# A change to a kernel

A Trainium2 kernel in raw Bass. Each change is traced through the code before it is run; then its result is given, and at the end why.

## The inputs

From the reference program:

~~~python
D_MODEL = 2048
BATCH = 1
SEQ = 256
DEPTH = 1
CTX_LEN = 256
GRID_W = 64
MLA_HEADS = 8
QK_NOPE_DIM = 128
QK_ROPE_DIM = 64
V_HEAD_DIM = 128
Q_LORA_RANK = 512
KV_LORA_RANK = 256
MLA_WIDTH = MLA_HEADS * V_HEAD_DIM
ATTN_SCALE = (QK_NOPE_DIM + QK_ROPE_DIM) ** -0.5
ROPE_BASE = 10000.0
Q_BLOCK = 128
CONV_WIDTH = D_MODEL - MLA_WIDTH
CONV_K = 3
Q_END = Q_LORA_RANK
KV_END = Q_END + KV_LORA_RANK
KR_END = KV_END + QK_ROPE_DIM
IN_COLS = KR_END + 3 * CONV_WIDTH
N_EXPERTS = 32
N_EXPERT_GROUPS = 4
TOPK_GROUPS = 2
TOP_K = 4
EXPERT_FF = 256
SHARED_FF = 512
ROUTED_SCALE = 2.5
N_MOD = 6
NORM_EPS = 1e-6
kernel_name = "hybrid_mla_shortconv_moe_dit_block"
_drawn_inputs = setup_inputs
def setup_inputs(seed: int = 0) -> dict:
    key = jax.random.key(seed)
    ks = jax.random.split(key, 26)
    f32 = jnp.float32
    def nrm(k, shape, s):
        return jax.random.normal(k, shape, f32) * s
    def gain(k, shape):
        return 1.0 + 0.02 * jax.random.normal(k, shape, f32)
    d = D_MODEL
    return {
        "x": nrm(ks[0], (BATCH, SEQ, d), 1.0),
        "c": nrm(ks[1], (BATCH, d), 1.0),
        "ctx": nrm(ks[2], (BATCH, CTX_LEN, d), 1.0),
        "c_ctx": nrm(ks[3], (d,), 1.0),
        "w_mod": nrm(ks[4], (DEPTH, d, N_MOD * d), 0.5 * d ** -0.5),
        "b_mod": nrm(ks[5], (DEPTH, N_MOD * d), 0.02),
        "attn_norm": gain(ks[6], (DEPTH, d)),
        "w_in": nrm(ks[7], (DEPTH, d, IN_COLS), d ** -0.5),
        "q_a_norm": gain(ks[8], (DEPTH, Q_LORA_RANK)),
        "w_q_b": nrm(ks[9], (DEPTH, Q_LORA_RANK, MLA_HEADS * (QK_NOPE_DIM + QK_ROPE_DIM)), Q_LORA_RANK ** -0.5),
        "kv_a_norm": gain(ks[10], (DEPTH, KV_LORA_RANK)),
        "w_kv_b": nrm(ks[11], (DEPTH, KV_LORA_RANK, MLA_HEADS * (QK_NOPE_DIM + V_HEAD_DIM)), KV_LORA_RANK ** -0.5),
        "conv_w": nrm(ks[12], (DEPTH, CONV_K, CONV_WIDTH), CONV_K ** -0.5),
        "o_norm_mla": gain(ks[13], (DEPTH, MLA_WIDTH)),
        "o_norm_conv": gain(ks[14], (DEPTH, CONV_WIDTH)),
        "w_out": nrm(ks[15], (DEPTH, d, d), d ** -0.5),
        "ffn_norm": gain(ks[16], (DEPTH, d)),
        "w_router": nrm(ks[17], (DEPTH, d, N_EXPERTS), d ** -0.5),
        "router_bias": nrm(ks[18], (DEPTH, N_EXPERTS), 0.01),
        "w_exp_gate": nrm(ks[19], (DEPTH, N_EXPERTS, d, EXPERT_FF), d ** -0.5),
        "w_exp_up": nrm(ks[20], (DEPTH, N_EXPERTS, d, EXPERT_FF), d ** -0.5),
        "w_exp_down": nrm(ks[21], (DEPTH, N_EXPERTS, EXPERT_FF, d), EXPERT_FF ** -0.5),
        "w_sh_gate": nrm(ks[22], (DEPTH, d, SHARED_FF), d ** -0.5),
        "w_sh_up": nrm(ks[23], (DEPTH, d, SHARED_FF), d ** -0.5),
        "w_sh_down": nrm(ks[24], (DEPTH, SHARED_FF, d), SHARED_FF ** -0.5),
        "final_norm": gain(ks[25], (d,)),
    }
def setup_inputs(seed=0):
    import zlib
    import numpy as np
    out = dict(_drawn_inputs(seed))
    spreads = {}
    factors = {'attn_norm': 3.251,
     'q_a_norm': 7.341,
     'o_norm_mla': 3.425,
     'o_norm_conv': 3.056,
     'final_norm': 2.717}
    for name, (base, spread) in spreads.items():
        noise = np.random.default_rng([zlib.crc32(name.encode()), seed]).standard_normal(out[name].shape)
        drawn = base * np.exp(spread * noise) if base else spread * noise
        out[name] = __import__('jax').numpy.asarray(drawn.astype(out[name].dtype))
    for name, factor in factors.items():
        out[name] = (out[name] * factor).astype(out[name].dtype)
    return out
~~~

## The kernel

This version passes the check below. Parts that the changes do not touch are left out, as marked.

~~~python
from contextlib import ExitStack
import numpy as np
import concourse.bass as bass
from concourse import mybir
from concourse.alu_op_type import AluOpType as ALU
ACT = mybir.ActivationFunctionType
AX = mybir.AxisListType
F32 = mybir.dt.float32
BF16 = mybir.dt.bfloat16
I32 = mybir.dt.int32
P = 128
D = 2048
T = 256
KC = D // P
HEADS, NOPE, ROPE, VD = 8, 128, 64, 128
QL, KVL = 512, 256
CW = D - HEADS * VD
KR0 = QL + KVL
CONV0 = KR0 + ROPE
NE, NG, FF = 32, 4, 256
EPS = 1e-6
# ... lines 22 to 27 left out
C_ID, C_ONE, C_ROTQ, C_DUP, C_ROTK = 0, 128, 256, 384, 512
# ... lines 29 to 41 left out
PLACE = [2 * s + h for s in (0, 1, 2, 3, 0, 1, 2, 3, 0, 1, 4, 2, 3, 0, 1, 4, 2, 3, 0, 5) for h in range(2)]
# ... lines 43 to 55 left out
V_AN, V_QN, V_KN, V_CW, V_OM, V_OC, V_FN = 0, 16, 20, 22, 46, 54, 62
NVEC = 78
# ... lines 58 to 65 left out
        for half in range(2):
# ... lines 67 to 89 left out
def block_kernel(nc, x, c, ctx_in, c_ctx, w_mod, b_mod, attn_norm, w_in, q_a_norm, w_q_b, kv_a_norm, w_kv_b,
                 conv_w, o_norm_mla, o_norm_conv, w_out, ffn_norm, w_router, router_bias,
                 w_exp_gate, w_exp_up, w_exp_down, w_sh_gate, w_sh_up, w_sh_down, final_norm, consts, out):
    with ExitStack() as stack:
        def sb(name, shape, dt=F32):
            return stack.enter_context(nc.sbuf_tensor(name, shape, dt))
        def sem(name):
            return stack.enter_context(nc.semaphore(name))
# ... lines 98 to 104 left out
        part = sb("part", [P, 2, 512])
        modT = sb("modT", [P, 96, 2])
        csT = sb("csT", [P, KC, 32])
# ... lines 108 to 112 left out
        vrow, brow = vbrow[:, 0:P], vbrow[:, P:2 * P]
        crow = sb("crow", [P, P])
        csil = sb("csil", [32, P])
        vecT = sb("vecT", [P, NVEC])
        bT = sb("bT", [P, 96])
        bT2 = sb("bT2", [P, 2 * KC])
        fnT = sb("fnT", [P, KC])
        amul = sb("amul", [P, KC, 2])
        amul2 = sb("amul2", [P, KC])
        stat = sb("stat", [P, 16])
# ... lines 123 to 131 left out
        tiny = sb("tiny", [P, 160])
# ... lines 133 to 136 left out
        xs = slot[4].rearrange("p (t d) -> p t d", t=2)
# ... lines 138 to 146 left out
        def unit(n):
            at = PLACE[n]
# ... lines 149 to 155 left out
        WI = KR0 + ROPE
        WI_SEM = (2, 1, 0, 5)
        wiq = [slot[s][:, 0:4 * WI].rearrange("p (k n) -> p k n", k=4) for s in WI_SEM]
        early = [buf.rearrange("p (k n) -> p k n", k=4) for buf in
# ... lines 160 to 179 left out
        nT = nreg[:, :].rearrange("p (c t) -> p c t", c=KC)
# ... lines 181 to 201 left out
        yparts.append([yes[:, 3072:3584], yes[:, 3584:4096],
                       csT[:, :, :].rearrange("p c n -> p (c n)").bitcast(BF16)[:, 0:512]])
# ... lines 204 to 207 left out
        homes += [conv[:, 1280:1536], cst[:, C_ROTQ:C_ROTQ + 256], csT[:, 0:8, :].rearrange("p c n -> p (c n)"), yspare[:, :], vbrow[:, :],
                  rtmp[:, 0:256]]
        yfirst = [[homes[3 * n + a].bitcast(BF16) for a in range(3)] for n in range(4)]
        yrest = [part[:, 0, :], part[:, 1, :]]
        slot_weight = tiny[:, 123:124]
# ... lines 213 to 216 left out
        ident, ones = cst[:, C_ID:C_ID + P], cst[:, C_ONE:C_ONE + P]
        cosT, sinT = cst[:, C_COS:C_COS + T], cst[:, C_SIN:C_SIN + T]
        sum4 = cst[:, C_SUM4:C_SUM4 + 32]
        before, iota = cst[:, C_TRI:C_TRI + P], cst[:, C_COS:C_COS + IOTA]
        low = cst[:, C_LOW:C_LOW + NG * NG].rearrange("p (a b) -> p a b", a=NG)
        tie, block_of, expert_of = cst[:, C_TIE:C_TIE + NE], cst[:, C_BLK:C_BLK + 4], cst[:, C_EXP:C_EXP + 1]
        ps = stack.enter_context(nc.psum_tensor("ps", [P, 8, 512], F32))
        LAT_BANKS, CTX_BANKS = (0, 2, 4), (1, 3, 5)
# ... lines 225 to 229 left out
        hsum = tiny[:, 140:148].rearrange("p (t n) -> p t n", t=2)
        finsum = tiny[:, 148:156].rearrange("p (t n) -> p t n", t=2)
        negmax, rowsum, rowmax, inverse = (tiny[:, 32:36], tiny[:, 36:40], tiny[:, 40:44], tiny[:, 44:48])
        small_in, x_in, ctx_ld, router_in, gain_in = (sem("small_in"), sem("x_in"), sem("ctx_ld"), sem("router_in"),
                                                      sem("gain_in"))
        w_full = [sem(f"w_full{s}") for s in range(6)]
# ... lines 236 to 242 stand in the diff
        shift_ready, shift_full, shift_out, nT_shift = (sem("shift_ready"), sem("shift_full"), sem("shift_out"),
                                                        sem("nT_shift"))
        xT_lat, xT_ctx = sem("xT_lat"), sem("xT_ctx")
        squares, xs_ready, amul_ready, xT_full, nT_lat, nT_ctx = (sem("squares"), sem("xs_ready"), sem("amul_ready"),
                                                                  sem("xT_full"), sem("nT_lat"), sem("nT_ctx"))
# ... lines 248 to 284 left out
        mean_sq, root, mean_wide, root_wide = sem("mean_sq"), sem("root"), sem("mean_wide"), sem("root_wide")
# ... lines 286 to 288 left out
        wm = w_mod[0].rearrange("(c p) n -> p c n", p=P)
        wi = w_in[0].rearrange("(c p) n -> p c n", p=P)
# ... lines 291 to 297 left out
        su = w_sh_up[0].rearrange("(q p j) n -> p q j n", q=4, j=4)
        sd = w_sh_down[0].rearrange("(c p) n -> p c n", p=P)
        def k_of(s, k):
            return slot[s].rearrange("p (k n) -> p k n", k=k)
        def by_row(v, n):
# ... lines 303 to 309 stand in the diff
        W_OUT = [(n, half) for n in range(4) for half in (1, 0)]
        USES = 7
        WO_USE = [((2, 0, 1)[j % 3], USES + j // 3 + 1) for j in range(len(W_OUT))]
        ATT_GROUP, OUT_GROUP = 16, 20
        ACC_STEPS = (5, 5, 5, 5, 4, 4, 4, 0)
        SUM_IN = {4: 17, 7: 18}
        OUT_SUM_AT = {1: 19, 2: 20, 3: 21, }
# ... lines 317 to 319 left out
        def _(sp):
            sp.dma_start(xres[:, :, :], x[0].rearrange("(t p) d -> p t d", p=P)).then_inc(x_in, 16)
            sp.dma_start(cst[:, :], consts[:, 0:NCONST]).then_inc(cst_in, 16)
            sp.dma_start(crow[0:KC, :], c.rearrange("b (c p) -> (b c) p", p=P)).then_inc(small_in, 16)
            sp.dma_start(crow[KC:2 * KC, :], c_ctx.rearrange("(c p) -> c p", p=P)).then_inc(small_in, 16)
            for at, src in ((V_AN, attn_norm[0]), (V_QN, q_a_norm[0]), (V_KN, kv_a_norm[0]), (V_OM, o_norm_mla[0]),
                            (V_OC, o_norm_conv[0]), (V_FN, ffn_norm[0])):
                n = src.shape[0] // P
                sp.dma_start(vrow[at:at + n, :], src.rearrange("(c p) -> c p", p=P)).then_inc(small_in, 16)
# ... lines 329 to 344 stand in the diff
            def wait_used(j):
                n, q = 2 + j // 4, j % 4
                if q == 3:
                    sp.wait_ge(mod_rows, n + 1)
                else:
                    sp.wait_ge(m_used, 3 * (n - 2) + q + 1)
            def load_early(n):
                for q in range(4):
# ... lines 353 to 355 left out
                    elif j >= 5:
                        sp.wait_ge(mod_rows, 2)
                    elif j == 1:
                        sp.wait_ge(xT_full, KC)
                    sp.dma_start(early[j % 7], mod_block(MOD_ORDER[n], 4 * q, 4)).then_inc(unit_in[j % 7], 16)
            def load_group(n, g, slots_, freed=None):
                for q in range(4):
                    if freed:
                        freed(n, q)
                    sp.dma_start(slots_[q], wm[:, 4 * q:4 * q + 4, bass.ds(g * 512, 512)]).then_inc(m_full[q], 16)
            def freed_by_pe(n, q):
                wait_used((22, 23, 17, 18)[q])
# ... lines 368 to 379 stand in the diff
                sp.dma_start(k_of(s, KC), wi[:, :, bass.ds(col + i * 256, 256)]).then_inc(w_full[s], 16)
            sp.wait_ge(mod_rows, 7)
            load_conv(0, 0, CONV0 + CW)
            load_group(8, 12, mslot, freed_by_pe)
# ... lines 384 to 396 left out
            for at, src in ((bT2[:, 0:KC], b_mod[0, 3 * D:4 * D]), (bT2[:, KC:2 * KC], b_mod[0, 4 * D:5 * D]),
                            (fnT[:, :], ffn_norm[0])):
                sp.dma_start(at.rearrange("p (q j) -> p q j", q=4), src.rearrange("(q p j) -> p q j", q=4, j=4))\
                  .then_inc(cols_in, 16)
            for s in range(2):
                sp.wait_ge(conv_full, 20 + 2 * s)
                sp.dma_start(slot[s][:, 0:3072].rearrange("p (k n) -> p k n", k=4), wq[:, :, 768 * s:768 * s + 768])\
                  .then_inc(w_full[s], 16)
            sp.wait_ge(conv_full, 24)
            sp.dma_start(k_of(2, 2), wkv).then_inc(w_full[2], 16)
            sp.dma_start(wr[:, :, :].rearrange("p (q j) n -> p q (j n)", q=4),
                         w_router[0].rearrange("(q p j) n -> p q (j n)", q=4, j=4)).then_inc(router_in, 16)
            sp.dma_start(rb[:, :], router_bias.to_broadcast([P, NE])).then_inc(router_in, 16)
            def load_out(j):
                (n, half), (s, use) = W_OUT[j], WO_USE[j]
                if j >= 3:
                    sp.wait_ge(wo_full if j % 2 == 0 else wo_half, (j - 3) // 2 + 1)
                sp.dma_start(k_of(s, 8), wo[:, 8 * half:8 * half + 8, 512 * n:512 * n + 512]).then_inc(w_full[s], 16)
            sp.wait_ge(conv_full, 24)
            sp.dma_start(gaB, b_mod[:, 2 * D:3 * D].to_broadcast([P, D])).then_inc(bias_in, 16)
# ... lines 417 to 420 left out
            sp.dma_start(gfB, b_mod[:, 5 * D:6 * D].to_broadcast([P, D])).then_inc(bias_in, 16)
# ... lines 422 to 439 left out
            def load_shared_up(i, src, half):
                s = SH_UP[i][0]
                for q in range(4):
                    sp.dma_start(slot[s][:, 1024 * q:1024 * q + 1024].rearrange("p (j n) -> p j n", j=4),
                                 src[:, q, :, 256 * half:256 * half + 256]).then_inc(w_full[s], 16)
# ... lines 445 to 515 left out
            sp.dma_start(gainB, final_norm.rearrange("(a d) -> a d", a=1).to_broadcast([P, D])).then_inc(gain_in, 16)
            for half in range(2):
                for t, done in ((0, fin_dve), (1, fin_act)):
                    sp.wait_ge(done, 2 * half + 2)
# ... lines 520 to 524 left out
        def _(pool):
            nc.gpsimd.memset(csT[:, :, :], 0.0).then_inc(zeroed, 1)
            nc.gpsimd.memset(upad[:, :, :], 0.0).then_inc(zeroed, 1)
            nc.gpsimd.memset(yspare[:, :], 0.0).then_inc(zeroed, 1)
            nc.gpsimd.memset(tiny[:, 16:30], 0.0).then_inc(zeroed, 1)
            roots = [0]
            def power(v):
                roots[0] += 1
                pool.wait_ge(mean_sq, roots[0])
                nc.gpsimd.tensor_tensor(v, v, cst[:, C_HALF:C_HALF + 1].to_broadcast(list(v.shape)), ALU.pow)\
                    .then_inc(root, 1)
            pool.wait_ge(cst_in, 16)
            power(tiny[:, 8:10])
            power(tiny[:, 10:12])
# ... lines 539 to 556 left out
            power(stat[:, 10:12])
# ... lines 558 to 560 left out
                nc.gpsimd.tensor_tensor(gained[:, 512 * n:512 * n + 512], xres[:, 1, 512 * n:512 * n + 512],
                                        gainB[:, 512 * n:512 * n + 512], ALU.mult).then_inc(fin_gain, 1)
            power(stat[:, 14:16])
        @block.tensor
        def _(pe):
# ... lines 566 to 579 stand in the diff
            def mod_sum(n):
                pe.wait_ge(acc_done, 16 * (n - 8) + 16)
                pe.wait_ge(modT_done, n)
            def mod_sum_cols(n, b):
                mod_sum(n)
                for j in range(4):
                    ins = mm(ps[:, 5, j:j + 1], sorted_part[:, b, 128 * j:128 * j + 128], ones[:, 0:1], True, True)
                ins.then_inc(mod_cols, 1)
            def mod_sum_wide(n):
                mod_sum(n)
                mm(ps[:, 5, :], ones, part[:, n % 2, :], True, True).then_inc(mod_cols, 1)
            def last_sums():
                for n in (22, 23):
                    pe.wait_ge(acc_done, 16 * (n - 8) + 16)
                    mm(ps[:, n - 16, :], ones, part[:, n % 2, :], True, True).then_inc(mod_cols, 1)
            def group_rows(n, bank):
                for k in range(KC):
                    q = k // 4
                    j = 4 * (n - 2) + q
                    if k % 4 == 0:
                        pe.wait_ge(unit_in[j % 7], 16 * (j // 7 + 1 + (j % 7 >= 5)))
                    ins = mm(ps[32 * (k % 4):32 * (k % 4) + 32, bank, :], csT[:, k, :], early[j % 7][:, k % 4, :],
# ... lines 602 to 620 stand in the diff
                        pe.wait_ge(done, j - 2)
                    for k in (2 * j, 2 * j + 1):
                        for t in range(2):
                            at = T * (k % 2) + 128 * t
                            ins = nc.tensor.transpose(ps[:, banks[j % 3], at:at + 128], rows[:, t, 128 * k:128 * k + 128],
# ... lines 626 to 675 stand in the diff
                kv_set(s, 0)
                mod_cols_of(2 * s, 0, 7)
                step_group(2 * s + 1)
                rotary_set(s)
                mod_cols_of(2 * s + 1, 1, 7)
                kv_set(s, 1)
            def shift_products():
                pe.wait_ge(shift_ready, LATE)
                pe.wait_ge(q_sq, 4)
                for bank, at, end in ((2, 0, QL), (3, QL, WI)):
                    for k in range(4 * LATE):
                        ins = mm(ps[32 * (k % 4):32 * (k % 4) + 32, bank, 0:end - at], shift_cols[:, k, :],
                                 wiq[k // 4][:, k % 4, at:end], k < 4, k >= 4 * LATE - 4)
                    ins.then_inc(shift_full, 1)
            def bias_columns():
# ... lines 691 to 693 left out
                mm(ps[0:64, 7, 396:398], shift_rows[:, KR0:WI], sum4[:, 0:2], True, True).then_inc(shift_full, 1)
# ... lines 695 to 703 left out
            def first_conv(ks):
                w = k_of(0, KC)
                for n, k in enumerate(ks):
                    if k < 4 * LATE:
                        pe.wait_ge(nT_shift, k + 1)
                    ins = mm(ps[:, BANKS_C[0], 0:T], w[:, k, 0:128], nT[:, k, 0:T], k == 4 * LATE, k == 4 * LATE - 1)
                if ks[-1] == 4 * LATE - 1:
                    ins.then_inc(conv_full, 1)
            def conv_blocks(i, s, banks, ms=(0, 1)):
                pe.wait_ge(w_full[s], 16 * i + 16 * 3)
                w = k_of(s, KC)
                for m in ms:
                    for k in range(KC):
                        ins = mm(ps[:, banks[m], 0:T], w[:, k, 128 * m:128 * m + 128], nT[:, k, 0:T],
                                 k == 0, k == KC - 1)
                    ins.then_inc(conv_full, 1)
            pe.wait_ge(w_full[0], 16 * 3)
# ... lines 721 to 735 left out
            with pe.Fori(1, 4) as i:
                conv_blocks(i, 0, BANKS_C, (0,))
                pe.wait_ge(modT_done, 2 * i + 8)
# ... lines 739 to 761 left out
            for s in range(2):
                w = slot[s][:, 0:3072].rearrange("p (k h n) -> p k h n", k=4, h=4)
                pe.wait_ge(w_full[s], 16 * USES)
# ... lines 765 to 775 left out
            pe.wait_ge(w_full[2], 16 * USES)
            pe.wait_ge(modT_done, 16)
# ... lines 778 to 835 left out
            for (n, half), (s, use) in zip(W_OUT, WO_USE):
                pe.wait_ge(w_full[s], 16 * use)
# ... lines 838 to 858 left out
                ins.then_inc(wo_full if half == 0 else wo_half, 1)
# ... lines 860 to 866 left out
            pe.wait_ge(modT_done, 22)
# ... lines 868 to 905 left out
            def shared_up(i, m, ks=range(KC)):
                s, use = SH_UP[2 * i + m // 2]
                if ks[0] == 0:
                    if m % 2 == 0:
                        pe.wait_ge(w_full[s], 16 * (use + 3))
# ... lines 911 to 924 left out
            nc.tensor.transpose(ps[:, 6, 0:128], vrow[:, :], ident).then_inc(sort_full, 1)
# ... lines 926 to 1099 left out
        def _(sc):
            def copy(o, i_):
                return nc.scalar.activation(o, i_, ACT.Copy)
            sc.wait_ge(x_in, 16)
            for t in range(2):
                nc.scalar.activation(nreg[:, 2048 * t:2048 * t + 2048], xres[:, t, :], ACT.Square,
                                     accum_out=stat[:, t:t + 1]).then_inc(squares, 1)
# ... lines 1107 to 1113 stand in the diff
                nc.scalar.activation(squared[:, 2048 * t:2048 * t + 2048], ctxs[:, t, :], ACT.Square,
                                     accum_out=stat[:, t + 2:t + 3]).then_inc(squares, 1)
            def rows_out(n, bank, b, first):
                sc.wait_ge(mod_rows, n + 1)
                if not first:
                    sc.wait_ge(mod_cols, n - 1)
# ... lines 1120 to 1136 stand in the diff
                        ins = nc.scalar.activation(nT[:, k, T:2 * T], nT[:, k, T:2 * T], ACT.Identity, bias=modT[:, k, 1:2],
                                                   scale=amul[:, k, 1:2])
                    ins.then_inc(nT_ctx, 1)
            for m in range(4):
                sc.wait_ge(q_full, m + 1)
                copy(q_raw[:, m, :], ps[:, m, 0:T]).then_inc(q_sq, 1)
            for n in (6, 7):
                rows_out(n, 7, n % 2, False)
            for n in range(2):
                sc.wait_ge(shift_full, n + 1)
                at, end, bank = ((0, QL, 2), (QL, WI, 3))[n]
                copy(shift_rows[:, at:end], ps[:, bank, 0:end - at]).then_inc(shift_out, 1)
# ... lines 1149 to 1173 left out
            with sc.Fori(0, 4) as i:
                sc.wait_ge(modT_done, 2 * i + 8)
                for m in range(2):
                    sc.wait_ge(conv_full, 6 * i + m + 1)
                    copy(gcs[:, m, :], ps[:, BANKS_C[m], 0:T]).then_inc(gc_out, 1)
            for j in range(0, 28, 2):
# ... lines 1180 to 1195 left out
                copy(dst, src).then_inc(proj_act, 1)
# ... lines 1197 to 1250 left out
            sc.wait_ge(root, 3)
            sc.wait_ge(mods_ready, 1)
            for n in range(3):
                nc.scalar.activation(by_row(xh[:, 1, 512 * n:512 * n + 512], 128), by_col(xres[:, 1, 512 * n:512 * n + 512]),
                                     ACT.Identity, scale=stat[:, 11:12]).then_inc(xh_act, 1)
# ... lines 1256 to 1264 left out
            copy(part[:, 0, 0:T], ps[:, 4, 0:T]).then_inc(rt_copied, 1)
# ... lines 1266 to 1268 left out
            for t in range(2):
                copy(parts[0][:, t, :], xh[:, t, :]).then_inc(split_act, 1)
            def shared_silu(n):
                sc.wait_ge(sh_gate, n + 1)
                nc.scalar.activation(shS[n], ps[:, n if n < 2 else 2 + n, 0:T], ACT.Silu).then_inc(sh_silu, 1)
            shared_silu(0)
            for t in range(2):
                sc.wait_ge(split_ready, t + 1)
                copy(parts[1][:, t, :], xh[:, t, :]).then_inc(split_act, 1)
# ... lines 1278 to 1285 left out
            def pair_pass(t, ahead=True, first=False, over=False):
# ... lines 1287 to 1291 left out
                nc.scalar.activation(act[:, 0, :], ps[:, 2, 0:FF], ACT.Silu).then_inc(silu_done, 1)
# ... lines 1293 to 1295 left out
                copy(actT[:, :, :].rearrange("p k s -> p (k s)"), ps[:, 3, 256:512]).then_inc(actT_out, 1)
                if ahead:
                    tokens_out(t + 1, 0)
                for n in range(4 if ahead or over else 0):
                    sc.wait_ge(y_gate, 4 * t + (n + 1))
                    copy(yparts_of(t)[n][0], ygate[:, n % 2, :]).then_inc(y_high, 1)
                    sc.wait_ge(y_rest, 4 * t + (n - 3 if over else n + 1))
                    copy(yparts_of(t)[n][1], yrest[n % 2]).then_inc(y_mid, 1)
# ... lines 1304 to 1353 left out
            sc.wait_ge(root, 4)
            for n in range(4):
                sc.wait_ge(fin_gain, n + 1)
                nc.scalar.activation(xres[:, 1, 512 * n:512 * n + 512], gained[:, 512 * n:512 * n + 512], ACT.Identity,
                                     scale=stat[:, 15:16]).then_inc(fin_act, 1)
        @block.vector
        def _(ve):
            V = nc.vector
            steps = [0]
            def link(ins):
                steps[0] += 1
                ins.then_inc(v_step, 1)
                ve.wait_ge(v_step, steps[0])
            roots = [0]
            wide = [0]
            def mean_square_wide(o, i_, n):
                V.tensor_scalar(o, i_, 1.0 / n, EPS, ALU.mult, ALU.add).then_inc(mean_wide, 1)
# ... lines 1371 to 1377 left out
            def rsqrt(o, i_, n):
                V.tensor_scalar(o, i_, 1.0 / n, EPS, ALU.mult, ALU.add).then_inc(mean_sq, 1)
                roots[0] += 1
                ve.wait_ge(root, roots[0])
            ve.wait_ge(squares, 2)
# ... lines 1383 to 1394 stand in the diff
                                ps[:, bank, :].rearrange("p (c q r) -> p c r q", c=4, q=4)[:, :, 0:2, :], AX.X, ALU.add)\
                    .then_inc(modT_done, 1)
            def accumulate(n, b, slots_=mslot, quarters=range(4), ks=range(4), by_feature=False):
                acc = part[:, b, :]
                for q in quarters:
                    if q == ks[0] == 0:
                        ve.wait_ge(mod_cols, n - 1)
                    if ks[0] == 0:
                        ve.wait_ge(m_full[q], 16 * (n - 7))
                    for k in ks:
                        w, scale = slots_[q][:, k, :], csT[:, 4 * q + k, 0:1]
# ... lines 1406 to 1416 left out
            def sum_out(n, g):
                ve.wait_ge(mod_cols, n + 1)
                V.tensor_copy(modT[:, bass.ds(4 * g, 4), 0:1], ps[:, 5, 0:4].unsqueeze(2)).then_inc(modT_done, 1)
            def gate_out(n, bank=5):
                gate, m = (gaB, n - ATT_GROUP) if n < OUT_GROUP else (gfB, n - OUT_GROUP)
                chunk = gate[:, 512 * m:512 * m + 512]
# ... lines 1423 to 1436 stand in the diff
                at = 4 * MOD_ORDER[n]
                link(V.tensor_tensor(modT[:, at:at + 4, :], modT[:, at:at + 4, :],
                                     bT[:, at:at + 4].unsqueeze(2).to_broadcast([P, 4, 2]), ALU.add))
                return V.scalar_tensor_tensor(out=amul[:, at - 16:at - 12, :], in0=modT[:, at:at + 4, :], scalar=1.0,
                                              in1=vecT[:, V_AN + at - 16:V_AN + at - 12].unsqueeze(2).to_broadcast([P, 4, 2]),
                                              op0=ALU.add, op1=ALU.mult)
            def shift_of(n, out_):
                cols_out(n, MOD_ORDER[n], 7)
# ... lines 1445 to 1458 stand in the diff
                    else:
                        ins = V.tensor_scalar(nT[:, k, 0:T], nT[:, k, 0:T], amul[:, k, 0:1], modT[:, k, 0:1], ALU.mult, ALU.add)
                    ins.then_inc(nT_lat, 1)
            for s in range(LATE):
                shift_of(6 + s, shift_cols[:, 4 * s:4 * s + 4, 0:2]).then_inc(shift_ready, 1)
                ve.wait_ge(shift_ready, s + 1)
                ve.wait_ge(mod_rows, 2 * s + 3)
                for k in range(4 * s, 4 * s + 4):
                    V.tensor_scalar(nT[:, k, 0:T], nT[:, k, 0:T], shift_cols[:, k, 0:1], None, ALU.add).then_inc(nT_shift, 1)
            accumulate(8, 0, by_feature=True)
            ve.wait_ge(shift_full, 3)
            V.tensor_copy(tiny[:, 16:28], ps[:, 7, 384:396])
            V.tensor_copy(tiny[0:64, 28:30], ps[0:64, 7, 396:398]).then_inc(shift_ready, 1)
            ve.wait_ge(shift_ready, LATE + 1)
            for m in range(4):
                ve.wait_ge(q_sq, m + 1)
                V.tensor_scalar(qaT[:, m, :], q_raw[:, m, :], in_bias[:, m, 0:1], vecT[:, V_QN + m:V_QN + m + 1], ALU.add, ALU.mult)\
                    .then_inc(q_out, 1)
            def kv_gain(m):
                ve.wait_ge(kv_sq, m + 1)
                for v in range(2):
                    ins = V.tensor_scalar(kvT[:, m, T * v:T * v + T], ps[:, 4 + m, T * v:T * v + T], in_bias[:, 4 + m, v:v + 1],
                                          vecT[:, V_KN + m:V_KN + m + 1], ALU.add, ALU.mult)
# ... lines 1482 to 1487 left out
            mean_square_wide(rowq, ps[:, 7, 0:T], QL)
# ... lines 1489 to 1538 left out
            ve.wait_ge(modT_done, 16)
# ... lines 1540 to 1618 left out
            ve.wait_ge(modT_done, ATT_GROUP + 3)
            for n in range(4):
                for g in ((19, 20), (21,), (22,), (23,))[n]:
                    accumulate(g, g % 2)
                if n == 3:
                    ve.wait_ge(modT_done, OUT_GROUP)
# ... lines 1625 to 1634 left out
            V.tensor_scalar(stat[:, 10:12], stat[:, 8:10], 1.0 / D, EPS, ALU.mult, ALU.add).then_inc(mean_sq, 1)
            roots[0] += 1
            ve.wait_ge(root, roots[0])
            ve.wait_ge(mods_ready, 1)
            for n in range(4):
                V.tensor_scalar(by_row(xh[:, 0, 512 * n:512 * n + 512], 128), by_col(xres[:, 0, 512 * n:512 * n + 512]),
                                stat[:, 10:11], None, ALU.mult).then_inc(xh_ready, 1)
# ... lines 1642 to 1725 left out
            V.tensor_scalar(sums[:, NE:2 * NE], blocks[:, 0:NE], tiny[:, 120:121], None, ALU.mult).then_inc(sort_in, 1)
# ... lines 1727 to 1787 left out
            def pair_pass(t, ahead, last=False, over=False, second=False):
# ... lines 1789 to 1791 left out
                V.tensor_reduce(slot_weight, ps[:, 3, 0:256], AX.X, ALU.add).then_inc(weight_ready, 1)
# ... lines 1793 to 1869 left out
            ve.wait_ge(modT_done, 24)
# ... lines 1871 to 1927 left out
~~~

## The check

Each version is built for the chip and then run in the instruction-level simulator with its race detector on. The run must end, and the outputs must be finite and agree with the reference within bounds. A version can fail by a data race, a semaphore race, a deadlock, NaN or inf, wrong values, a read of memory that it has not written, or a refusal by the build. The simulator fills memory that was never written with NaN and refuses most reads of bytes that still belong to an earlier tile.

## Change 1, to the kernel above

~~~diff
--- before.py
+++ after.py
@@ -236,7 +236,7 @@
         m_full = [sem(f"m_full{s}") for s in range(4)]
         m_used = sem("m_used")
         cst_in = sem("cst_in")
-        zeroed, silu_c, small_T, small_done = sem("zeroed"), sem("silu_c"), sem("small_T"), sem("small_done")
+        zeroed, first_act, first_pe, first_dve = sem("zeroed"), sem("first_act"), sem("first_pe"), sem("first_dve")
         mod_rows, part_full, mod_cols, modT_done = (sem("mod_rows"), sem("part_full"), sem("mod_cols"),
                                                     sem("modT_done"))
         ctxs_ready = sem("ctxs_ready")
@@ -303,7 +303,6 @@
             return v.rearrange("p (j c) -> p j c", c=n)
         def by_col(v):
             return v.rearrange("p (c j) -> p j c", j=4)
-        FIRST = 0
         MOD_ORDER = [4, 5, 6, 2, 7, 3, 0, 1]
         SETS = 4
         LATE = 2
@@ -329,16 +328,15 @@
             sp.dma_start(vrow[V_CW:V_CW + 24, :], conv_w[0].rearrange("k (c p) -> (k c) p", p=P)).then_inc(small_in, 16)
             sp.dma_start(brow[0:96, :], b_mod[0].rearrange("(c p) -> c p", p=P)).then_inc(small_in, 16)
             sp.dma_start(ctxs, ctx_in[0].rearrange("(t p) d -> p t d", p=P)).then_inc(ctx_ld, 16)
-            def load_in(s):
-                for half in range(2 if s == 0 else 1):
-                    ks = slice(2 * half, 2 * half + 2) if s == 0 else slice(0, 4)
-                    sp.dma_start(wiq[s][:, ks, :], wi[:, 4 * s + ks.start:4 * s + ks.stop, 0:WI])\
-                      .then_inc(w_full[WI_SEM[s]], 16)
+            def load_in(s, ks):
+                sp.dma_start(wiq[s][:, ks, :], wi[:, 4 * s + ks.start:4 * s + ks.stop, 0:WI]).then_inc(w_full[3 if s == 0 and ks.start == 2 else WI_SEM[s]], 16)
             def mod_block(g, k, n):
                 return wm[:, k:k + n, g * 512:g * 512 + 512]
-            for s in range(2):
-                sp.dma_start(k_of(s, 8), mod_block(MOD_ORDER[0], 8 * s, 8)).then_inc(w_full[s], 16)
-            load_in(0)
+            for h in range(2):
+                at = MOD_ORDER[0] * 512 + 256 * h
+                sp.dma_start(k_of(h, KC), wm[:, :, at:at + 256]).then_inc(w_full[h], 16)
+                for ks in (slice(2, 4),) if h else (slice(0, 1), slice(1, 2)):
+                    load_in(0, ks)
             sp.dma_start(k_of(5, 8), mod_block(MOD_ORDER[1], 0, 8)).then_inc(w_full[5], 16)
             for q in (2, 3):
                 sp.dma_start(early[q + 3], mod_block(MOD_ORDER[1], 4 * q, 4)).then_inc(unit_in[q + 3], 16)
@@ -368,12 +366,12 @@
             def freed_by_dve(n, q):
                 sp.wait_ge(acc_done, 16 * (n - 9) + (4 * q + 4))
             sp.wait_ge(mod_rows, 1)
-            load_in(1)
+            load_in(1, slice(0, 4))
             load_early(2)
-            load_in(2)
+            load_in(2, slice(0, 4))
             load_early(3)
             load_early(4)
-            load_in(3)
+            load_in(3, slice(0, 4))
             for n in (5, 6, 7):
                 load_early(n)
             def load_conv(i, s, col):
@@ -566,14 +564,14 @@
             def mm(o, l, r, start, stop):
                 return nc.tensor.matmul(o, l, r, start=start, stop=stop)
             pe.wait_ge(cst_in, 16)
-            pe.wait_ge(silu_c, 1)
-            nc.tensor.transpose(ps[:, 7, 0:32], csil[:, :], ident[0:32, 0:32])
-            nc.tensor.transpose(ps[:, 7, 64:64 + NVEC], vrow[0:NVEC, :], ident[0:NVEC, 0:NVEC])
-            nc.tensor.transpose(ps[:, 7, 256:352], brow[0:96, :], ident[0:96, 0:96]).then_inc(small_T, 1)
+            def small_columns():
+                pe.wait_ge(first_act, 1)
+                nc.tensor.transpose(ps[:, 7, 0:32], csil[:, :], ident[0:32, 0:32])
+                nc.tensor.transpose(ps[:, 7, 64:64 + NVEC], vrow[0:NVEC, :], ident[0:NVEC, 0:NVEC])
+                nc.tensor.transpose(ps[:, 7, 256:352], brow[0:96, :], ident[0:96, 0:96]).then_inc(first_pe, 1)
             def mod_cols_of(n, b, bank=5):
                 pe.wait_ge(part_full, n + 1)
-                if n is not FIRST:
-                    pe.wait_ge(modT_done, n)
+                pe.wait_ge(modT_done, n)
                 for j in range(4):
                     ins = nc.tensor.transpose(ps[:, bank, 128 * j:128 * j + 128], part[:, b, 128 * j:128 * j + 128], ident)
                 ins.then_inc(mod_cols, 1)
@@ -602,19 +600,26 @@
                              k < 4, k >= 12)
                     if k % 4 == 3:
                         ins.then_inc(m_used if q < 3 else mod_rows, 1)
-            def first_rows(n, k):
-                s = k // 8 if n == 0 else 5
-                if n and k >= 8:
-                    if k % 4 == 0:
+            def half_rows(h):
+                pe.wait_ge(w_full[h], 16)
+                for k in range(KC):
+                    ins = mm(ps[32 * (k % 4):32 * (k % 4) + 32, 7, 256 * h:256 * h + 256], csT[:, k, :], k_of(h, KC)[:, k, :],
+                             k < 4, k >= 12)
+                ins.then_inc(mod_rows if h else first_pe, 1)
+            def half_cols(h):
+                pe.wait_ge(part_full if h else first_act, 2 - h)
+                for j in (2 * h, 2 * h + 1):
+                    ins = nc.tensor.transpose(ps[:, 7, 128 * j:128 * j + 128], part[:, 0, 128 * j:128 * j + 128], ident)
+                ins.then_inc(mod_cols if h else first_pe, 1)
+            def second_rows():
+                for k in range(KC):
+                    if k == 0:
+                        pe.wait_ge(w_full[5], 16)
+                    elif k in (8, 12):
                         pe.wait_ge(unit_in[k // 4 + 3], 16)
-                    w = early[k // 4 + 3][:, k % 4, :]
-                else:
-                    if k % 8 == 0:
-                        pe.wait_ge(w_full[s], 16)
-                    w = k_of(s, 8)[:, k % 8, :]
-                ins = mm(ps[32 * (k % 4):32 * (k % 4) + 32, 7, :], csT[:, k, :], w, k < 4, k >= 12)
-                if k == KC - 1:
-                    ins.then_inc(mod_rows, 1)
+                    w = k_of(5, 8)[:, k, :] if k < 8 else early[k // 4 + 3][:, k % 4, :]
+                    ins = mm(ps[32 * (k % 4):32 * (k % 4) + 32, 7, :], csT[:, k, :], w, k < 4, k >= 12)
+                ins.then_inc(mod_rows, 1)
             def rows_T(rows, done, banks, js):
                 for j in js:
                     if j >= 3:
@@ -626,50 +631,61 @@
                                                       ident)
                     ins.then_inc(xT_full, 1)
             pe.wait_ge(xs_ready, 2)
-            rows_T(xs, xT_lat, LAT_BANKS, range(KC // 2))
-            pe.wait_ge(small_done, 1)
-            for k in range(KC):
-                first_rows(0, k)
+            rows_T(xs, xT_lat, LAT_BANKS, range(4))
+            small_columns()
+            rows_T(xs, xT_lat, LAT_BANKS, range(4, KC // 2))
+            pe.wait_ge(first_dve, 1)
+            half_rows(0)
             pe.wait_ge(ctxs_ready, 2)
             pe.wait_ge(xT_lat, KC // 2)
             rows_T(ctxs, xT_ctx, CTX_BANKS, range(3))
-            mod_cols_of(FIRST, 0, 7)
+            half_cols(0)
             rows_T(ctxs, xT_ctx, CTX_BANKS, range(3, KC // 2))
-            def query_set(s, ms):
-                pe.wait_ge(nT_lat, 4 * s + 4)
-                pe.wait_ge(w_full[WI_SEM[s]], 16 * 2)
+            def query_set(s, ms, ks=range(4)):
+                pe.wait_ge(nT_lat, 4 * s + ks[-1] + 1)
+                if s == 0:
+                    pe.wait_ge(w_full[3 if ks[0] else 2], 16 if ks[0] else 32)
+                else:
+                    pe.wait_ge(w_full[WI_SEM[s]], 16 * 2)
                 for m in ms:
-                    for k in range(4 * s, 4 * s + 4):
-                        ins = mm(ps[:, m, 0:T], wiq[s][:, k % 4, 128 * m:128 * m + 128], nT[:, k, 0:T],
-                                 k == 0, k == KC - 1)
+                    for k in ks:
+                        ins = mm(ps[:, m, 0:T], wiq[s][:, k, 128 * m:128 * m + 128], nT[:, 4 * s + k, 0:T],
+                                 4 * s + k == 0, 4 * s + k == KC - 1)
                     if s == SETS - 1:
                         ins.then_inc(q_full, 1)
-            def rotary_set(s):
-                for k in range(4 * s, 4 * s + 4):
+            def rotary_set(s, ks=range(4)):
+                pe.wait_ge(nT_ctx, 4 * s + ks[-1] + 1)
+                for k in ks:
                     r = 64 * (k % 2)
-                    ins = mm(ps[r:r + 64, 6, :], wiq[s][:, k % 4, KR0:WI], nT[:, k, :], k < 2, k >= 14)
+                    ins = mm(ps[r:r + 64, 6, :], wiq[s][:, k, KR0:WI], nT[:, 4 * s + k, :], 4 * s + k < 2, 4 * s + k >= 14)
                 if s == SETS - 1:
                     ins.then_inc(kr_full, 1)
-            def kv_set(s, m):
-                pe.wait_ge(nT_ctx, 4 * s + 4)
-                for k in range(4 * s, 4 * s + 4):
-                    ins = mm(ps[:, 4 + m, :], wiq[s][:, k % 4, QL + 128 * m:QL + 128 * m + 128], nT[:, k, :],
-                             k == 0, k == KC - 1)
+            def kv_set(s, m, ks=range(4)):
+                pe.wait_ge(nT_ctx, 4 * s + ks[-1] + 1)
+                for k in ks:
+                    ins = mm(ps[:, 4 + m, :], wiq[s][:, k, QL + 128 * m:QL + 128 * m + 128], nT[:, 4 * s + k, :],
+                             4 * s + k == 0, 4 * s + k == KC - 1)
                 if s == SETS - 1:
                     ins.then_inc(kv_full, 1)
             def step_group(n):
                 pe.wait_ge(modT_done, n)
                 group_rows(n, 7)
-            query_set(0, (0, 2))
+            query_set(0, (0, 2), (0, 1))
             pe.wait_ge(xT_ctx, KC // 2)
-            query_set(0, (1, 3))
+            query_set(0, (1, 3), (0, 1))
+            pe.wait_ge(first_dve, 2)
+            half_rows(1)
+            rotary_set(0, (0, 1))
+            kv_set(0, 0, (0, 1))
+            half_cols(1)
+            kv_set(0, 1, (0, 1))
+            query_set(0, range(4), (2, 3))
             pe.wait_ge(modT_done, 1)
-            for k in range(KC):
-                first_rows(1, k)
-            kv_set(0, 0)
+            second_rows()
+            rotary_set(0, (2, 3))
+            kv_set(0, 0, (2, 3))
             mod_cols_of(1, 1, 7)
-            rotary_set(0)
-            kv_set(0, 1)
+            kv_set(0, 1, (2, 3))
             for s in range(1, SETS):
                 query_set(s, range(4))
                 step_group(2 * s)
@@ -1107,7 +1123,7 @@
             sc.wait_ge(root, 1)
             nc.scalar.activation(xs[:, 1, :], xres[:, 1, :], ACT.Identity, scale=tiny[:, 9:10]).then_inc(xs_ready, 1)
             sc.wait_ge(small_in, 16 * 10)
-            nc.scalar.activation(csil[:, :], crow[0:32, :], ACT.Silu).then_inc(silu_c, 1)
+            nc.scalar.activation(csil[:, :], crow[0:32, :], ACT.Silu).then_inc(first_act, 1)
             sc.wait_ge(ctx_ld, 16)
             squared = kq[:, :].bitcast(BF16)
             for t in range(2):
@@ -1120,17 +1136,21 @@
                 copy(part[:, b, :], ps[:, bank, :]).then_inc(part_full, 1)
             sc.wait_ge(root, 2)
             nc.scalar.activation(ctxs[:, 1, :], ctxs[:, 1, :], ACT.Identity, scale=tiny[:, 11:12]).then_inc(ctxs_ready, 1)
-            rows_out(0, 7, 0, True)
+            sc.wait_ge(first_pe, 2)
+            copy(part[:, 0, 0:256], ps[:, 7, 0:256]).then_inc(first_act, 1)
             for j in range(KC // 2):
                 sc.wait_ge(xT_full, KC // 2 + j + 1)
                 copy(nT[:, 2 * j:2 * j + 2, T:2 * T], ps[:, CTX_BANKS[j % 3], :].rearrange("p (k t) -> p k t", k=2))\
                     .then_inc(xT_ctx, 1)
             sc.wait_ge(xT_ctx, KC // 2)
-            for s in range(SETS):
+            for s, ks in ((0, (0, 1)), (0, (2, 3)), (1, range(4, 8)), (2, range(8, 12)), (3, range(12, 16))):
+                if s == 0 and ks[0] == 2:
+                    sc.wait_ge(mod_rows, 1)
+                    copy(part[:, 0, 256:512], ps[:, 7, 256:512]).then_inc(part_full, 1)
                 for n in ((), (1,), (2, 3), (4, 5))[s]:
                     rows_out(n, 7, n % 2, n == 1)
-                sc.wait_ge(amul_ready, s + 1)
-                for k in range(4 * s, 4 * s + 4):
+                sc.wait_ge(amul_ready, s + 1 + (ks[0] > 0))
+                for k in ks:
                     if s < LATE:
                         ins = nc.scalar.activation(nT[:, k, T:2 * T], nT[:, k, T:2 * T], ACT.Identity, scale=amul[:, k, 1:2])
                     else:
@@ -1383,12 +1403,12 @@
             rsqrt(tiny[:, 8:10], stat[:, 0:2], D)
             V.tensor_scalar(xs[:, 0, :], xres[:, 0, :], tiny[:, 8:9], None, ALU.mult).then_inc(xs_ready, 1)
             ve.wait_ge(zeroed, 4)
-            ve.wait_ge(small_T, 1)
-            for v in range(2):
-                V.tensor_copy(csT[:, :, v:v + 1], ps[:, 7, 16 * v:16 * v + 16].rearrange("p (c a) -> p c a", a=1))
-            V.tensor_copy(vecT[:, :], ps[:, 7, 64:64 + NVEC])
-            V.tensor_copy(bT[:, :], ps[:, 7, 256:352]).then_inc(small_done, 1)
-            ve.wait_ge(small_done, 1)
+            def small_out():
+                ve.wait_ge(first_pe, 1)
+                for v in range(2):
+                    V.tensor_copy(csT[:, :, v:v + 1], ps[:, 7, 16 * v:16 * v + 16].rearrange("p (c a) -> p c a", a=1))
+                V.tensor_copy(vecT[:, :], ps[:, 7, 64:64 + NVEC])
+                V.tensor_copy(bT[:, :], ps[:, 7, 256:352]).then_inc(first_dve, 1)
             def cols_out(n, g, bank=5):
                 ve.wait_ge(mod_cols, n + 1)
                 V.tensor_reduce(modT[:, bass.ds(4 * g, 4), :],
@@ -1423,14 +1443,39 @@
                 ve.wait_ge(bias_in, 32)
                 ve.wait_ge(mod_cols, n + 1)
                 V.tensor_tensor(chunk, chunk, ps[:, bank, :], ALU.add).then_inc(modT_done, 1)
-            for j in range(KC // 2):
-                ve.wait_ge(xT_full, j + 1)
-                V.tensor_copy(nT[:, 2 * j:2 * j + 2, 0:T], ps[:, LAT_BANKS[j % 3], :].rearrange("p (k t) -> p k t", k=2))\
-                    .then_inc(xT_lat, 1)
+            def latent_out(js):
+                for j in js:
+                    ve.wait_ge(xT_full, j + 1)
+                    V.tensor_copy(nT[:, 2 * j:2 * j + 2, 0:T], ps[:, LAT_BANKS[j % 3], :].rearrange("p (k t) -> p k t", k=2))\
+                        .then_inc(xT_lat, 1)
+            latent_out(range(4))
+            small_out()
+            latent_out((4, 5))
             ve.wait_ge(squares, 4)
-            rsqrt(tiny[:, 10:12], stat[:, 2:4], D)
+            V.tensor_scalar(tiny[:, 10:12], stat[:, 2:4], 1.0 / D, EPS, ALU.mult, ALU.add).then_inc(mean_sq, 1)
+            roots[0] += 1
+            latent_out((6, 7))
+            ve.wait_ge(root, roots[0])
             V.tensor_scalar(ctxs[:, 0, :], ctxs[:, 0, :], tiny[:, 10:11], None, ALU.mult).then_inc(ctxs_ready, 1)
             ve.wait_ge(xT_lat, KC // 2)
+            ve.wait_ge(first_dve, 1)
+            def first_scale(h):
+                at, ks = 4 * MOD_ORDER[0] + 2 * h, slice(2 * h, 2 * h + 2)
+                ve.wait_ge(mod_cols if h else first_pe, 1 if h else 3)
+                V.tensor_reduce(modT[:, at:at + 2, :],
+                                ps[:, 7, 256 * h:256 * h + 256].rearrange("p (c q r) -> p c r q", c=2, q=4)[:, :, 0:2, :], AX.X, ALU.add)\
+                    .then_inc(modT_done if h else first_dve, 1)
+                ve.wait_ge(modT_done if h else first_dve, 2 - h)
+                link(V.tensor_tensor(modT[:, at:at + 2, :], modT[:, at:at + 2, :],
+                                     bT[:, at:at + 2].unsqueeze(2).to_broadcast([P, 2, 2]), ALU.add))
+                V.scalar_tensor_tensor(out=amul[:, ks, :], in0=modT[:, at:at + 2, :], scalar=1.0,
+                                       in1=vecT[:, V_AN + 2 * h:V_AN + 2 * h + 2].unsqueeze(2).to_broadcast([P, 2, 2]),
+                                       op0=ALU.add, op1=ALU.mult).then_inc(amul_ready, 1)
+                ve.wait_ge(amul_ready, h + 1)
+                for k in (2 * h, 2 * h + 1):
+                    V.tensor_scalar(nT[:, k, 0:T], nT[:, k, 0:T], amul[:, k, 0:1], None, ALU.mult).then_inc(nT_lat, 1)
+            first_scale(0)
+            first_scale(1)
             def scale_of(n):
                 cols_out(n, MOD_ORDER[n], 7)
                 ve.wait_ge(modT_done, n + 1)
@@ -1445,14 +1490,14 @@
                 ve.wait_ge(modT_done, n + 1)
                 at = 4 * MOD_ORDER[n]
                 return V.tensor_tensor(out_, modT[:, at:at + 4, :], bT[:, at:at + 4].unsqueeze(2).to_broadcast([P, 4, 2]), ALU.add)
-            for s in range(SETS):
+            for s in range(1, SETS):
                 n = (0, 1, 2, 4)[s]
                 if s < LATE:
                     scale_of(n).then_inc(amul_ready, 1)
                 else:
                     link(scale_of(n))
                     shift_of(n + 1, modT[:, 4 * s:4 * s + 4, :]).then_inc(amul_ready, 1)
-                ve.wait_ge(amul_ready, s + 1)
+                ve.wait_ge(amul_ready, s + 2)
                 for k in range(4 * s, 4 * s + 4):
                     if s < LATE:
                         ins = V.tensor_scalar(nT[:, k, 0:T], nT[:, k, 0:T], amul[:, k, 0:1], None, ALU.mult)
~~~

### Trace

1. The diff, hunk by hunk.
- Semaphores: `silu_c`, `small_T`, `small_done` go; `first_act`, `first_pe`, `first_dve` come. `FIRST` goes.
- SP: `load_in(s, ks)`; the first modulation group is split by columns into slots 0 and 1; `w_full[3]` gets one increment of 16.
- PE: `small_columns`, `half_rows`, `half_cols`, `second_rows`; set 0 of the query, rotary and kv products is split into chunks (0,1) and (2,3).
- ACT: `part` is copied in two halves, and the nT_ctx loop has five entries.
- DVE: `small_out`, `latent_out`, `first_scale`; `amul_ready` counts shift by one.

2. Loads. `k_of(h, KC)` views a slot of 4096 elements (8 x 512 before) as 16 x 256, and `wm[:, :, at:at + 256]` is [128,16,256]. `w_full[0]` and `w_full[1]` get 16 each, as before. h=0 also loads `slice(0, 1)` and `slice(1, 2)` of wiq[0], so `w_full[2]` reaches 32; h=1 loads `slice(2, 4)` on `w_full[3]`. `query_set(0, …, (0, 1))` waits for 32 on `w_full[2]`, which needs both DMAs in full. Chunk (2,3) waits for 16 on `w_full[3]`. Later totals for slots 0, 1 and 2 are unchanged, so `16 * i + 16 * 3` still fits: 16+16+16 in slots 0 and 1, 32+16 in slot 2.

3. Does another wait use `w_full[3]`? Printed waits on literal indices are 0, 1, 2 and 5; the W_OUT slots are 2, 0, 1. `SH_UP` and its table are left out, so a use of slot 3's semaphore there cannot be settled. No printed line shows one.

4. Slot reuse. SP waits `mod_rows` 1 before `load_in(1, …)` into slot 1 and `load_in(2, …)` into slot 0. `mod_rows` 1 now comes from `half_rows(1)`, after `half_rows(0)` on PE. Matmuls complete in program order by the Trainium skill's TensorE page, so both slots are read out. That increment also comes later than before, after the transposes of xs and ctxs, so the `early` loads behind it are no less protected.

5. Counts of the new semaphores. `first_act`: csil gives 1, `copy(part[:, 0, 0:256], …)` gives 2. `first_pe`: small_columns 1, `half_rows(0)` 2, `half_cols(0)` 3. `first_dve`: bT copy 1, first reduce 2. Each is raised by one engine only. Waits: `small_columns` first_act 1; `half_cols(0)` first_act 2-0 = 2; `half_cols(1)` part_full 2-1 = 1; DVE first_pe 1 and 3; ACT first_pe 2; PE first_dve 1 and 2. All agree.

6. Bank 7 in time.
- PE writes columns 0:352; DVE copies them out and raises first_dve 1; PE waits for it and then runs `half_rows(0)` in 0:256.
- ACT copies after first_pe 2; PE transposes after first_act 2; DVE reduces after first_pe 3 and raises first_dve 2.
- `half_rows(1)` waits first_dve 2 and writes 256:512; ACT copies after mod_rows 1, PE transposes after part_full 1, DVE reduces after mod_cols 1 and raises modT_done 1. `second_rows` waits modT_done 1.

Could the start flags of `half_rows(1)` damage the first half? The skill's PSUM page says that they clear bits over the bank but not data, and the first half has already been reduced. Within a half, k = 0..3 start one quadrant each and k = 4..15 add. No two engines meet in the bank.

7. First reads. csT zeros come from the Pool memset; DVE waits `zeroed` 4 before `small_out`, and PE waits first_dve 1. vrow and brow are covered through csil: ACT waits `16 * 10`, and the loads on `small_in` are 2+6+1+1 = 10. `vecT` and `bT` are read in `first_scale` after `ve.wait_ge(first_dve, 1)`.

8. `first_scale` by hand. h=0: at = 16, modT[:,16:18]; 256 columns viewed as c=2, q=4, r=32, rows 0:2 kept, reduced over q to [P,2,2]. h=1: at = 18, bank columns 256:512, vecT V_AN+2, amul 2:4. The dependent DVE steps are separated: a wait on the reduce's semaphore, `link` after the bias, then `ve.wait_ge(amul_ready, h + 1)` before amul is used. The skill's VectorE page reports stale reads of a small scalar operand between two consecutive DVE ops without such a wait, and here the wait is there.

9. `amul_ready` totals: 1 and 2 from `first_scale`, then 3, 4, 5 for s = 1..3. DVE waits `s + 2` = 3, 4, 5. ACT waits `s + 1 + (ks[0] > 0)`: 1, 2, 3, 4, 5. They match. part_full is 1 after the second half and 2 after `rows_out(1)`; `mod_cols_of(1, 1, 7)` asks for 2. `rows_out(2)` rewrites part[:,0] only after mod_cols 1, which follows both half transposes on PE.

10. Does an early wait close a cycle? PE transposes xs 0..3 (j=3 needs xT_lat 1), then needs csil, which ACT issues after xs_ready. DVE copies 0..3, then waits first_pe 1, already issued by PE. PE j=7 needs xT_lat 5; DVE's (4, 5) give 6 before `squares` 4 is asked for. ACT's wait on first_pe 2 needs only `half_rows(0)`, ahead of PE's ctxs wait. ctxs transposes j=3..7 need xT_ctx, which ACT gives after its part copy. PE's nT_lat 2 needs `first_scale(0)`, hence first_pe 3, earlier on PE. ACT's second entry needs mod_rows 1, and `half_rows(1)` precedes the rotary wait nT_ctx 2, which entry one meets. Chunk (2,3) needs nT_lat 4 from mod_cols 1, issued before. Everything advances.

11. Split products. Starts use `4 * s + k == 0` and stops `== KC - 1`. Set 0 starts at k=0 in banks 0-3, 4 and 5; chunk (2,3) adds. Rotary k=0,1 start separate 64-partition halves of bank 6. Do rotary and kv read unscaled latent columns? `nT[:, 4 * s + k, :]` spans both halves; the preceding query chunk waited nT_lat 2, then 4, and nT_ctx is awaited in the function. Banks 0, 2, 4 are free after `xT_lat` 8; 1, 3, 5 after `xT_ctx` 8, waited before banks 1 and 3 are touched.

12. The later shift rewrites nT for k=0..3 after mod_rows 3. Group 2's rows come after every set 0 product on PE, the last being `kv_set(0, 1, (2, 3))`, so the overwrite is safe. Pool's root 2 still follows mean_sq 2, with `roots[0]` raised to 2 before the wait.

13. Forecast: every printed count, bank handover and read order closes. The riskiest new access is `half_rows(1)` in bank 7 beside the first half's reduce, closed by `pe.wait_ge(first_dve, 2)`. The remaining doubt is `w_full[3]` in the lines left out. A pass is expected.

Verdict before the run: it passes the check (chance of passing: 82 in 100).

### Result

The version passed the check. It also gave the right result on a Trainium2 chip.

## Why change 1 passed

A near version failed with a semaphore race:

~~~text
SemaphoreRace: PE (I-2195) waits for semaphore $107 w_full2 >= 16, which can be met by SP (I-66) (incremented it to 16) and also by SP (I-68) (incremented it to 32): on hardware the wait may pass after either.
~~~

From that version to this one:

~~~diff
--- before.py
+++ after.py
@@ -307,5 +307,4 @@
         SETS = 4
         LATE = 2
-        W_IN_USE = (1, 2, 2, 2)
         W_OUT = [(n, half) for n in range(4) for half in (1, 0)]
         USES = 7
@@ -331,5 +330,5 @@
             sp.dma_start(ctxs, ctx_in[0].rearrange("(t p) d -> p t d", p=P)).then_inc(ctx_ld, 16)
             def load_in(s, ks):
-                sp.dma_start(wiq[s][:, ks, :], wi[:, 4 * s + ks.start:4 * s + ks.stop, 0:WI]).then_inc(w_full[WI_SEM[s]], 16)
+                sp.dma_start(wiq[s][:, ks, :], wi[:, 4 * s + ks.start:4 * s + ks.stop, 0:WI]).then_inc(w_full[3 if s == 0 and ks.start == 2 else WI_SEM[s]], 16)
             def mod_block(g, k, n):
                 return wm[:, k:k + n, g * 512:g * 512 + 512]
@@ -337,5 +336,6 @@
                 at = MOD_ORDER[0] * 512 + 256 * h
                 sp.dma_start(k_of(h, KC), wm[:, :, at:at + 256]).then_inc(w_full[h], 16)
-                load_in(0, slice(2 * h, 2 * h + 2))
+                for ks in (slice(2, 4),) if h else (slice(0, 1), slice(1, 2)):
+                    load_in(0, ks)
             sp.dma_start(k_of(5, 8), mod_block(MOD_ORDER[1], 0, 8)).then_inc(w_full[5], 16)
             for q in (2, 3):
@@ -644,5 +644,8 @@
             def query_set(s, ms, ks=range(4)):
                 pe.wait_ge(nT_lat, 4 * s + ks[-1] + 1)
-                pe.wait_ge(w_full[WI_SEM[s]], 32 if s == 0 and ks[-1] == 3 else 16 * W_IN_USE[s])
+                if s == 0:
+                    pe.wait_ge(w_full[3 if ks[0] else 2], 16 if ks[0] else 32)
+                else:
+                    pe.wait_ge(w_full[WI_SEM[s]], 16 * 2)
                 for m in ms:
                     for k in ks:
~~~

The likeliest break was the split load of the first `w_in` set: PE now starts on chunks (0, 1) while the DMA of chunks (2, 3) may still be in flight. It holds because the two groups count on different semaphores: `w_full[3 if s == 0 and ks.start == 2 else WI_SEM[s]]`. The early chunk's two DMAs bring `w_full[2]` to 32 and PE waits for 32; the late one brings `w_full[3]` to 16 and PE waits for 16. Each wait needs every increment issued so far on its semaphore.

In the near version both halves, one DMA each, counted on `w_full[2]`, and the early query chunk waited for 16 (`16 * W_IN_USE[s]`, with `W_IN_USE[0]` = 1). The message names that wait, met by I-66 (to 16) or by I-68 (to 32). The skill's DMA page gives the rule: engines finish independently, so increments of two DMAs in flight on one semaphore can mix, and 16 proves neither complete. The kernel before the change also put both halves on `w_full[2]`, but waited for 32 only.

Splitting the early half into `slice(0, 1), slice(1, 2)` keeps `w_full[2]` at 32, so the later wait `16 * i + 16 * 3` still fits after one conv load.

The trace in hindsight. Step 2 decided it: it counted 32 on `w_full[2]` from both early DMAs in full and 16 on `w_full[3]`, which is exactly the difference from the near version.

Step 3 has one false detail: "Printed waits on literal indices are 0, 1, 2 and 5". The literal ones are `w_full[0]`, `w_full[2]` and `w_full[5]`, besides the new `w_full[3 if ks[0] else 2]`; index 1 is reached only through variables such as `h` and `s`.

The same step left open a later use of `w_full[3]` through `SH_UP`, whose table is left out. The simulator's pass settles that for the checker, and the right result on the chip agrees.

To carry over. When a load is split so that a consumer can start on its first part, check that no wait for a partial count shares its semaphore with a DMA whose increment it does not count and which is ordered neither after the wait nor after the increments that the wait counts. Recount the totals that later waits on that semaphore expect.
